# A change to a kernel

A Trainium2 kernel in raw Bass. Each change is traced through the code before it is run; then its result is given, and at the end why.

## The inputs

From the reference program:

~~~python
D_MODEL = 1024
BATCH = 1
SEQ = 1024
DEPTH = 1
DEC_BATCH = 8
DEC_SEQ = 4
PAST_LEN = 1024
PAGE_SIZE = 128
N_HEADS = 8
HEAD_DIM = 64
KV_HEADS = 4
ATT_WIDTH = N_HEADS * HEAD_DIM
IDX_HEADS = 8
IDX_DIM = 64
TOPK_MAX = 256
Q_BLOCK = 128
HG_HEADS = 4
HG_KDIM = 128
HG_VDIM = 128
HG_KWIDTH = HG_HEADS * HG_KDIM
HG_VWIDTH = HG_HEADS * HG_VDIM
HG_CHUNK = 64
D_FF = 2816
ROPE_THETA = 10000.0
NORM_EPS = 1e-6
_SEGMENTS = (ATT_WIDTH, KV_HEADS * HEAD_DIM, KV_HEADS * HEAD_DIM,
             IDX_HEADS * IDX_DIM, IDX_DIM, IDX_HEADS,
             HG_KWIDTH, HG_KWIDTH, HG_VWIDTH, HG_VWIDTH,
             D_MODEL, D_MODEL)
IN_COLS = sum(_SEGMENTS)
kernel_name = 'hybrid_dsa_hgrn2_macaron_step'
F32 = jnp.float32
~~~

The reference program's inputs, by name, type and shape:

~~~text
x_prompt: float32 [1, 1024, 1024]
x_sample: float32 [8, 4, 1024]
cache_k: float32 [1, 80, 128, 4, 64]
cache_v: float32 [1, 80, 128, 4, 64]
cache_idx_k: float32 [1, 80, 128, 64]
state_hgrn: float32 [1, 8, 4, 128, 128]
page_table: int32 [8, 8]
hg_lower_bound: float32 [2, 512]
ffn1_norm: float32 [1, 1024]
ffn1_w_gate: float32 [1, 1024, 2816]
ffn1_w_up: float32 [1, 1024, 2816]
ffn1_w_down: float32 [1, 2816, 1024]
mix_norm: float32 [1, 1024]
w_in: float32 [1, 1024, 5704]
q_norm: float32 [1, 64]
k_norm: float32 [1, 64]
hg_norm: float32 [1, 128]
w_branch_attn: float32 [1, 512, 1024]
w_branch_hgrn: float32 [1, 512, 1024]
w_out: float32 [1, 1024, 1024]
ffn2_norm: float32 [1, 1024]
ffn2_w_gate: float32 [1, 1024, 2816]
ffn2_w_up: float32 [1, 1024, 2816]
ffn2_w_down: float32 [1, 2816, 1024]
~~~

## The kernel

This version passes the check below. Parts that the changes do not touch are left out, as marked.

~~~python
import math
from contextlib import ExitStack
import numpy as np
import concourse.bass as bass
from concourse import mybir
from concourse.bass import DynSlice
F32 = mybir.dt.float32
F32R = mybir.dt.float32r
I32 = mybir.dt.int32
ACT = mybir.ActivationFunctionType
ALU = mybir.AluOpType
AX = mybir.AxisListType
P = 128
D = 1024
KD = D // P
# ... lines 16 to 18 left out
DB, DT = 8, 4
# ... lines 20 to 23 left out
TP = 1152
# ... lines 25 to 30 left out
UNIT = 1024
class Scope:
    retired = []
    def __init__(self, nc, tag):
        self.nc, self.tag, self.stack, self.sems, self.cleared = nc, tag, ExitStack(), [], []
        self.blocks = ExitStack()
# ... lines 37 to 41 left out
        for sem in self.cleared:
# ... lines 43 to 46 left out
    def sb(self, name, shape, dt=F32, side=None, align=32):
        return self.stack.enter_context(self.nc.sbuf_tensor(f"{self.tag}_{name}", shape, dt, side=side, align_bytes=align))
    def ps(self, name, shape, dt=F32):
        return self.stack.enter_context(self.nc.psum_tensor(f"{self.tag}_{name}", shape, dt))
    def sem(self, name):
        self.sems.append(self.nc.alloc_semaphore(name=f"{self.tag}_{name}"))
        return self.sems[-1]
# ... lines 54 to 56 left out
        for sem in Scope.retired:
# ... lines 58 to 63 left out
def idle_products(nc, out, ident, count):
    for _ in range(count):
        nc.tensor.matmul(out, ident[:, :], ident[:, :], start=True, stop=True)
RAW = 3
# ... lines 68 to 70 left out
def feed_forward(nc, tag, xT, hhi, hlo, gain, w_gate, w_up, w_down, ident, ones, x_in=None, gain_row=None, next_gain=None,
# ... lines 72 to 75 left out
    with Scope(nc, tag) as s:
        raw = s.sb("raw", [P, RAW, UNIT])
        whi = s.sb("whi", [P, 6, UNIT], F32R)
        wlo = s.sb("wlo", [P, 6, UNIT], F32R)
# ... lines 80 to 84 left out
        g = s.sb("gain", [P, KD])
# ... lines 86 to 103 left out
        w_hi_done, w_lo_done = s.sem("w_hi_done"), s.sem("w_lo_done")
# ... lines 105 to 138 left out
        def _(sp):
            def load(i, u, wait=True):
                if wait:
                    sp.wait_ge(w_lo_done, 6 * i + u - RAW + 1)
                if u < 4:
                    src = (wg, wu)[u % 2][:, :, DynSlice((2 * i + u // 2) * P, P)]
                    dst = raw[:, u % RAW, :].rearrange("p (k f) -> p k f", k=KD)
                else:
                    src = wd[DynSlice(2 * i + u - 4, 1)].rearrange("a p n -> (a p) n")
                    dst = raw[:, u % RAW, :]
                sp.dma_start(dst, src).then_inc(raw_loaded[u % RAW], 16)
# ... lines 150 to 280 left out
            def hi(i, u):
                if u < 4:
                    if not isinstance(i, int) or i:
                        act.wait_ge(gu_done, QS * i)
                elif not isinstance(i, int) or i:
                    act.wait_ge(down_done, OUTS_PER * i)
                act.wait_ge(raw_loaded[u % RAW], 32 * i + 16 * (u // RAW) + 16)
                nc.scalar.activation(whi[:, u, :], raw[:, u % RAW, :], ACT.Copy).then_inc(w_hi_done, 1)
# ... lines 289 to 384 left out
        def _(dve):
            steps = [0]
            def done(ins):
                ins.then_inc(step, 1)
                steps[0] += 1
                dve.wait_ge(step, steps[0])
# ... lines 391 to 415 left out
            def keep_y_lo(n):
                for h in range(2):
                    k = slice(h * HALF, (h + 1) * HALF)
                    dve.wait_ge(y_hi_kept, 2 * n + h + 1)
                    nc.vector.tensor_tensor(hlo[:, k, tokens(n)], dn[:, 2 + h, :].rearrange("p (a b) -> p a b", b=P)[
                        :, :, 0:width(n)], hhi[:, k, tokens(n)], ALU.subtract).then_inc(y_lo_kept, 1)
            def lo(u):
                dve.wait_ge(w_hi_done, u + 1)
                nc.vector.tensor_tensor(wlo[:, u, :], raw[:, u % RAW, :], whi[:, u, :], ALU.subtract).then_inc(w_lo_done, 1)
# ... lines 425 to 580 left out
        def _(pe):
# ... lines 582 to 628 left out
            def gate_up(i, q, between=None):
                c, b = q // 2, q % 2
                if c == 0:
                    pe.wait_ge(w_lo_done, 6 * i + 2 * b + 2)
# ... lines 633 to 650 left out
            def down(i, j):
                c, k = j // KD, j % KD
                if j == 0:
                    pe.wait_ge(w_lo_done, 6 * i + 6)
# ... lines 655 to 726 left out
HEADS, KV = 8, 4
CW = 256
# ... lines 729 to 736 left out
WS = 4
# ... lines 738 to 743 left out
def token_projections(nc, hhi, hlo, w_in, q_gain, k_gain, cos, sin, ident, qT_d, kT_d, qiT_d, kiT_d, wi_d, hv_d,
# ... lines 745 to 748 left out
    with Scope(nc, "tok") as s:
        raw = s.sb("raw", [P, 2, KD, CW])
        whi = s.sb("whi", [P, WS, KD, CW], F32R)
        wlo = s.sb("wlo", [P, WS, KD, CW], F32R)
# ... lines 753 to 766 left out
        proj = s.ps("proj", [P, 4, 512])
        turned = s.ps("turned", [P, 2, 4, P])
        w_loaded = [s.sem(f"w_loaded{n}") for n in range(2)]
        tables_in, table_in = s.sem("tables_in"), s.sem("table_in")
        w_hi_done, w_lo_done = s.sem("w_hi_done"), s.sem("w_lo_done")
# ... lines 772 to 790 left out
        def count(f, m):
# ... lines 792 to 794 left out
        wv = w_in[0].rearrange("(k p) f -> p k f", p=P)
        @block.sync
        def _(sp):
            def load(c):
                if c >= 2:
                    sp.wait_ge(w_lo_done, c - 1)
                w, at = width(c), CHUNKS[c][1]
                sp.dma_start(raw[:, c % 2, :, 0:w], wv[:, :, at:at + w]).then_inc(w_loaded[c % 2], 16)
# ... lines 803 to 807 left out
            sp.dma_start(table[:, :], page_table.rearrange("(a b) n -> a (b n)", a=1)).then_inc(table_in, 16)
# ... lines 809 to 812 left out
            for m in range(M):
# ... lines 814 to 840 left out
                if n == TT - 1 and turns(m):
                    sp.wait_ge(kept_done, count(turns, m + 1))
# ... lines 843 to 852 left out
        def _(pool):
            s.clear_retired(pool)
            for c in range(NC):
                w = width(c)
                pool.wait_ge(w_hi_done, c + 1)
                nc.gpsimd.tensor_tensor(wlo[:, c % WS, :, 0:w], raw[:, c % 2, :, 0:w], whi[:, c % WS, :, 0:w],
                                        ALU.subtract).then_inc(w_lo_done, 1)
        @block.tensor
        def _(pe):
# ... lines 862 to 872 left out
            for m in range(M):
                c, n = STEPS[m]
                w = width(c)
                if n == 0:
                    pe.wait_ge(w_lo_done, c + 1)
# ... lines 878 to 890 left out
        def _(act):
            def hi(c):
                w = width(c)
                act.wait_ge(w_loaded[c % 2], 16 * (c // 2) + 16)
                if c >= WS:
                    act.wait_ge(proj_done, STEPS.index((c - WS, TT - 1)) + 1)
                nc.scalar.activation(whi[:, c % WS, :, 0:w], raw[:, c % 2, :, 0:w], ACT.Copy).then_inc(w_hi_done, 1)
            def keep(m):
# ... lines 899 to 901 left out
                act.wait_ge(turn_done, count(turns, m + 1))
# ... lines 903 to 911 left out
                nc.scalar.activation(dst, src, ACT.Copy).then_inc(kept_done, 1)
            hi(0)
            hi(1)
            for m in range(M):
# ... lines 916 to 920 left out
                nc.scalar.activation(taken[:, m % 4, 0:w], proj[:, m % 4, 0:w], ACT.Copy).then_inc(take_done, 1)
                if normed(m):
                    act.wait_ge(take_done, m + 1)
                    nc.scalar.activation(sq[:, m % 2, :], taken[:, m % 4, :], ACT.Square).then_inc(sq_done, 1)
                    act.wait_ge(inv_done, count(normed, m + 1))
# ... lines 926 to 932 left out
        def _(dve):
            steps = [0]
            def done(ins):
                ins.then_inc(step, 1)
                steps[0] += 1
                dve.wait_ge(step, steps[0])
# ... lines 939 to 949 left out
            for m in range(M):
# ... lines 951 to 953 left out
                if normed(m):
                    dve.wait_ge(sq_done, count(normed, m + 1))
# ... lines 956 to 959 left out
                    dve.wait_ge(root_done, count(normed, m + 1))
# ... lines 961 to 963 left out
                    g = gains[:, 0 if kind(m) == "q" else 1, :].unsqueeze(1).broadcast_to([P, 4, HD])
# ... lines 965 to 968 left out
                if m >= 4:
                    dve.wait_ge(take_done, m + 1)
                    if turns(m - 4):
                        dve.wait_ge(turn_done, count(turns, m - 3))
# ... lines 973 to 978 left out
                elif kind(m) == "ki":
# ... lines 980 to 984 left out
                    nc.vector.tensor_scalar(out[:, slot, 2 * HD:2 * HD + HEADS], taken[:, slot, HD:HD + HEADS],
                                            float(HEADS) ** -0.5, None, ALU.mult).then_inc(out_done, 1)
# ... lines 987 to 995 left out
SLABS = TILES - 2 + 1
TOPK = 256
PAGES = 8
# ... lines 999 to 1002 left out
FLOOR = -3.0e38
MASKED = -1.0e30
N_POOL = 80
SLOTS = 4
def slab_width(s):
# ... lines 1008 to 1014 stand in the diff
        q_new = s.sb("q_new", [P, 4, NS])
        k_lo = s.sb("k_lo", [P, T], F32R)
        k_hi = s.sb("k_hi", [P, T], F32R)
        w = s.sb("w", [P, TILES, HEADS])
        w_rows = s.sb("w_rows", [P, 2])
# ... lines 1020 to 1030 left out
        turned = s.ps("turned", [P, 2, 512])
# ... lines 1032 to 1036 left out
        loads = [s.sem("q_new_in"), s.sem("kiT_in"), s.sem("w_in"), s.sem("w_rows_in"), s.sem("sel_in"), s.sem("floor_in")]
        q_new_in, kiT_in, w_in, w_rows_in, sel_in, floor_in = loads
# ... lines 1039 to 1045 left out
        steps = [(t, h) for t in range(2, TILES) for h in range(HEADS)]
        def split_lo(pool, t):
# ... lines 1048 to 1051 left out
            nc.gpsimd.tensor_tensor(q, q_raw[HD:P, :, :], q, ALU.subtract).then_inc(q_lo_done, 1)
            pool.wait_ge(q_lo_done, t - 1)
        @block.sync
        def _(sp):
            sp.dma_start(q_new[:, :, :], qiT_d[:, :, SEQ:T].rearrange("b p t -> p b t")).then_inc(q_new_in, 16)
            sp.dma_start(k_raw, kiT_d[0]).then_inc(kiT_in, 16)
            sp.dma_start(w[:, :, :], wi_d[0:SEQ].rearrange("(n p) h -> p n h", p=P)).then_inc(w_in, 16)
            for h in range(4):
# ... lines 1060 to 1065 stand in the diff
                for half in range(2):
                    for e in range(2):
                        sp.dma_start(q_raw[half * HD:(half + 1) * HD, :, :].rearrange("p (b e) t -> p e b t", e=2)[:, e],
                                     qiT_d[:, e * HD:(e + 1) * HD, t * P:(t + 1) * P].rearrange("b p t -> p b t")
                                     ).then_inc(q_in, 16)
        @block.gpsimd
        def _(pool):
# ... lines 1073 to 1078 stand in the diff
                if t + 2 < TILES:
                    split_lo(pool, t + 2)
                pool.wait_ge(head_added, HEADS * (t - 1))
                d = scores[:, t - 2, t * P:(t + 1) * P]
                nc.gpsimd.affine_select(out=d, in_=d, compare_op=ALU.is_ge, fill=FLOOR, base=0, pattern=[[-1, P]],
                                        channel_multiplier=1).then_inc(masked, 1)
        @block.tensor
        def _(pe):
            def turn(b):
                if b == 0:
                    pe.wait_ge(pages_in, 16 * DB * PAGES)
                else:
                    pe.wait_ge(past_lo_done, 2 * b)
                for x in range(2):
                    for g in range(4):
                        for half in range(2):
                            last = nc.tensor.matmul(turned[half * HD:(half + 1) * HD, x, g * PS:(g + 1) * PS],
                                                    pages[:, PAGES * b + 4 * x + g, :], ident[:, :], start=True, stop=True)
# ... lines 1097 to 1106 left out
            idle_products(nc, big[:, 0:P], ident, 36)
# ... lines 1108 to 1123 left out
            idle_products(nc, turned[:, 0, 0:P], ident, 16)
# ... lines 1125 to 1131 left out
            for a, (t, h) in enumerate(steps):
# ... lines 1133 to 1137 left out
                    pe.wait_ge(q_lo_done, t - 1)
                at = (a + 2) % 3 * 1024
                for x in range(0, (t + 1) * P, 512):
                    n = min(512, (t + 1) * P - x)
                    nc.tensor.matmul(big[:, at + x:at + x + n], q_both[:, t % 2, h, :], k_hi[:, x:x + n], start=True,
                                     stop=False)
# ... lines 1144 to 1149 stand in the diff
                nc.scalar.wait_ge(head_scored, HEADS * (t - 3))
            nc.scalar.activation(q_both[:, t % 2, :, :], q_raw[:, :, :], ACT.Copy).then_inc(q_hi_done, 1)
        @block.scalar
        def _(act):
            act.wait_ge(kiT_in, 16)
            nc.scalar.activation(k_hi[:, :], k_raw, ACT.Copy).then_inc(k_hi_done, 1)
            act.wait_ge(spread_done, 1)
            nc.scalar.activation(wide_hi[:, :], wide, ACT.Copy).then_inc(wide_hi_done, 1)
            for b in range(DB):
                for x in range(2):
                    cols = slice(x * 512, (x + 1) * 512)
                    act.wait_ge(page_turned, 2 * b + x + 1)
# ... lines 1162 to 1167 stand in the diff
            for half in range(2):
                nc.scalar.activation(relus[:, half, 0:SW], big[:, half * 1536:half * 1536 + SW], ACT.Relu,
                                     scale=HD ** -0.5).then_inc(sample_relu, 1)
            for a, (t, h) in enumerate(steps):
                if h == 0 and 3 <= t < TILES - 1:
                    split_hi(t + 1)
# ... lines 1174 to 1185 left out
        def _(dve):
# ... lines 1187 to 1192 left out
            nc.vector.tensor_tensor(wide_lo[:, :], wide, wide_hi[:, :], ALU.subtract
                                    ).then_inc(wide_lo_done, 1)
            for b in range(DB):
                for x in range(2):
                    cols = slice(x * 512, (x + 1) * 512)
                    dve.wait_ge(past_hi_done, 2 * b + x + 1)
                    nc.vector.tensor_tensor(past_lo[:, b % 2, cols], turned[:, x, :], past_hi[:, b % 2, cols],
                                            ALU.subtract).then_inc(past_lo_done, 1)
# ... lines 1201 to 1209 left out
            nc.vector.tensor_tensor(scores[:, SLABS - 1, PAST:SW], big[:, PAST:SW], floor[:, :], ALU.add
                                    ).then_inc(sample_done, 1)
            nc.vector.tensor_copy(scores[:, SLABS - 1, 0:PAST], big[:, 0:PAST]).then_inc(sample_done, 1)
            dve.wait_ge(w_in, 16)
            for a, (t, h) in enumerate(steps):
                dve.wait_ge(relu_done, a + 1)
                n = (t + 1) * P
                sc = scores[:, t - 2, 0:n]
                if h == 0:
                    i = nc.vector.tensor_scalar(sc, relus[:, a % 3, 0:n], w[:, t, 0:1], None, ALU.mult)
                else:
                    dve.wait_ge(head_added, a)
                    i = nc.vector.scalar_tensor_tensor(sc, relus[:, a % 3, 0:n], w[:, t, h:h + 1], sc, ALU.mult, ALU.add)
# ... lines 1223 to 1276 stand in the diff
                        page = sp.value_load(table[0:1, DynSlice(at, 1)], min_val=0, max_val=N_POOL - 1)
                        sp.dma_start(pages[:, DynSlice(at, 1), :].rearrange("p a d -> p (a d)"),
                                     cache_k[DynSlice(page, 1)].rearrange("a s d -> (a s) d")).then_inc(pages_in, 16)
            sections(sp, body)
# ... lines 1281 to 1299 stand in the diff
                            last = split_product(nc, proj[:, u, c, 0:w_c], whi[:, u, w], wlo[:, u, w], hhi[:, k, cols],
                                                 hlo[:, k, cols], k == 0, k == KD - 1)
                        last.then_inc(proj_done, 1)
            sections(pe, body)
        @block.scalar
        def _(act):
# ... lines 1306 to 1315 stand in the diff
                        cols, w_c = slice(CHUNK[c][0], CHUNK[c][0] + CHUNK[c][1]), CHUNK[c][1]
                        act.wait_ge(proj_done, 6 * pair + 3 * u + c + 1)
                        if kind == "forget":
                            nc.scalar.activation(stage[:, u, 1, cols], proj[:, u, c, 0:w_c], ACT.Sigmoid, scale=-1.0
                                                 ).then_inc(kept_done, 1)
                        func = ACT.Silu if kind == "silu" else ACT.Sigmoid
                        nc.scalar.activation(stage[:, u, 0, cols], proj[:, u, c, 0:w_c], func).then_inc(proj_read, 1)
                    if not last:
                        hi(u, pair + 1)
                    act.wait_ge(proj_read, 6 * pair + 3 * u + 3)
                    act.dma_start(feat_d[DynSlice(at + 2 * i + u, 1)].rearrange("a p t -> (a p) t"), stage[:, u, 0, :]
                                  ).then_inc(stage_stored[u], 16)
                    if kind == "forget":
# ... lines 1329 to 1336 stand in the diff
        @block.vector
        def _(dve):
            steps = [0]
            def count_all(r):
                for x in range(SLABS):
                    n = slab_width(x)
                    if x >= 2:
                        dve.wait_ge(passes, SLABS * r + x - 1)
                    flags = (over, equal)[x % 2]
                    nc.vector.tensor_scalar(flags[:, 0:n], scores[:, x, 0:n], thr[:, x:x + 1].bitcast(F32), None,
                                            ALU.is_ge, ALU.add, accum_out=count[:, x:x + 1]).then_inc(passes, 1)
                dve.wait_ge(passes, SLABS * (r + 1))
            def done(ins, at=None):
                ins.then_inc(step, 1)
# ... lines 1351 to 1374 stand in the diff
                done(nc.vector.tensor_scalar(over[:, 0:n], sc, t, None, ALU.is_gt, ALU.add, accum_out=count[:, x:x + 1]))
                done(nc.vector.tensor_scalar(count[:, x:x + 1], count[:, x:x + 1], -1.0, float(TOPK), ALU.mult, ALU.add))
                done(nc.vector.tensor_scalar(equal[:, 0:n], sc, t, None, ALU.is_equal))
                done(nc.vector.tensor_tensor_scan(rank[:, 0:n], equal[:, 0:n], equal[:, 0:n], 0.0, ALU.add, ALU.max))
                done(nc.vector.scalar_tensor_tensor(equal[:, 0:n], rank[:, 0:n], count[:, x:x + 1], equal[:, 0:n],
                                                    ALU.is_le, ALU.mult))
                done(nc.vector.scalar_tensor_tensor(over[:, 0:n], equal[:, 0:n], -1.0, over[:, 0:n], ALU.add, ALU.add))
                done(nc.vector.tensor_scalar(masks[:, x, 0:n], over[:, 0:n], -MASKED, None, ALU.mult))
def attention(nc, mixed_d, masks, pages, first_pages_in, table, qT_d, kT_d, v_prompt, v_sample, cache_k, cache_v, causal, own,
              ident, values_in):
# ... lines 1385 to 1387 left out
    with Scope(nc, "att") as s:
# ... lines 1389 to 1417 left out
        turned = s.ps("turned", [P, 2, 512])
        names = ("q_new", "k_new", "k0", "k1", "v", "v_new", "causal", "own")
        loaded = {n: s.sem(f"{n}_in") for n in names}
        pages_in = [s.sem(f"pages_in{n}") for n in range(SLOTS)]
# ... lines 1422 to 1436 left out
        hi_done, lo_done = s.sem("hi_done"), s.sem("lo_done")
        block = s.block()
        steps = [(i, h) for i in range(TILES) for h in range(HEADS)]
# ... lines 1440 to 1449 left out
        def load_pages(engine, cache, b, sems, which):
# ... lines 1451 to 1455 left out
        def load_values(engine, which, sems):
            for b in range(SLOTS):
                engine.wait_ge(page_turned, 4 * (DB - SLOTS + b + 1))
                load_pages(engine, cache_v, b, sems, which)
            for b in range(SLOTS, DB):
                engine.wait_ge(s_out, b - SLOTS + 1)
                load_pages(engine, cache_v, b, sems, which)
        @block.gpsimd
        def _(pool):
            s.clear_retired(pool)
            def split_q(i):
# ... lines 1467 to 1469 left out
                nc.gpsimd.tensor_copy(q_both[:, i % 2, :, :], q_raw[:, :, :]).then_inc(hi_done, 1)
                pool.wait_ge(hi_done, i + 3)
                lo = q_both[HD:P, i % 2, :, :]
                nc.gpsimd.tensor_tensor(lo, q_raw[HD:P, :, :], lo, ALU.subtract).then_inc(lo_done, 1)
                pool.wait_ge(lo_done, i + 3)
            for G in range(2):
                pool.wait_ge(loaded[f"k{G}"], 32)
                hi, lo = k_hi[:, 2 * G:2 * G + 2, :], k_lo[:, 2 * G:2 * G + 2, :]
                nc.gpsimd.tensor_copy(hi, k_raw[G]).then_inc(hi_done, 1)
                pool.wait_ge(hi_done, G + 1)
                nc.gpsimd.tensor_tensor(lo, k_raw[G], hi, ALU.subtract).then_inc(lo_done, 1)
# ... lines 1481 to 1486 left out
        def _(sp):
            for n, dst, src in (("q_new", q_new[:, :, :], qT_d[:, :, SEQ:T].rearrange("b p t -> p b t")),
                                ("k_new", k_new[:, :, :], kT_d[:, :, SEQ:T].rearrange("b p t -> p b t"))):
                sp.dma_start(dst, src).then_inc(loaded[n], 16)
            def load_q(i):
                t = tile(i)
                if i:
                    sp.wait_ge(lo_done, i + 2)
# ... lines 1495 to 1502 left out
            for G in range(2):
                for half in range(2):
                    sp.dma_start(k_raw[G][half * HD:(half + 1) * HD],
                                 kT_d[G, :, 0:SEQ].rearrange("(e p) t -> p e t", e=2)).then_inc(loaded[f"k{G}"], 16)
# ... lines 1507 to 1510 left out
            for n, dst, src in (("v", v[:, :, :], v_prompt.rearrange("(n p) d -> p n d", p=P)),
                                ("v_new", v_new[:, :], v_sample), ("own", own_sb[:, :, :], own),
                                ("causal", causal_sb[:, :], causal)):
                sp.dma_start(dst, src).then_inc(loaded[n], 16)
# ... lines 1515 to 1528 left out
        def _(pe):
            def turn(b):
                if b == 0:
                    pe.wait_ge(first_pages_in, 16 * SLOTS * PAGES)
                if b >= SLOTS:
                    pe.wait_ge(pages_in[b % SLOTS], 16 * PAGES * (b // SLOTS))
# ... lines 1535 to 1544 left out
            pe.wait_ge(loaded["k_new"], 16)
# ... lines 1546 to 1562 left out
            def score(a):
# ... lines 1564 to 1567 left out
                if h == 0:
                    pe.wait_ge(lo_done, i + 3)
# ... lines 1570 to 1595 left out
            pe.wait_ge(loaded["v_new"], 16)
# ... lines 1597 to 1604 left out
            def mix_pages(share):
                b, share = divmod(share, PAGE_SHARES)
                if share == 0:
                    pe.wait_ge(pages_in[b % SLOTS], 16 * (PAGES * (DB // SLOTS - 1) + SP_PAGES * (b // SLOTS + 1)))
# ... lines 1609 to 1634 left out
            def mix(a):
                i, h = steps[a]
                t = tile(i)
                if a == 0:
                    pe.wait_ge(loaded["v"], 16)
# ... lines 1640 to 1670 left out
        def _(act):
            act.wait_ge(spread_done, 1)
            for b in range(DB):
                for G in range(2):
# ... lines 1675 to 1677 left out
                    nc.scalar.activation(past[:, b % 2, G, 512:1024], turned[:, 1, :], ACT.Copy).then_inc(high_kept, 1)
# ... lines 1679 to 1692 left out
            act.wait_ge(lo_done, 2)
# ... lines 1694 to 1728 left out
        def _(dve):
            nc.vector.memset(wide[:, :], 0.0).then_inc(zeroed, 1)
            dve.wait_ge(zeroed, 1)
            dve.wait_ge(loaded["q_new"], 16)
            nc.vector.tensor_copy(spread(wide[:, :]), q_new[:, :, :].rearrange("p h (b j) -> p b h j", j=DT)
                                  ).then_inc(spread_done, 1)
            for b in range(DB):
                for G in range(2):
# ... lines 1737 to 1739 left out
                    nc.vector.tensor_copy(past[:, b % 2, G, 0:512], turned[:, 0, :]).then_inc(low_kept, 1)
# ... lines 1741 to 1746 left out
            dve.wait_ge(loaded["own"], 16)
# ... lines 1748 to 1756 left out
            def masked_scores(a):
# ... lines 1758 to 1765 left out
                if t == 1 and h == 0:
                    dve.wait_ge(loaded["causal"], 16)
# ... lines 1768 to 1781 left out
            for a in range(len(steps) + 5):
                if a >= 11 and (a - 3) % HEADS == 0:
# ... lines 1784 to 1792 left out
                    for G in range(2):
# ... lines 1794 to 1796 left out
                        nc.vector.tensor_tensor(dst, src, w.broadcast_to([P, 2, 2, HD]), ALU.mult).then_inc(heads_done, 1)
                if 0 < a < len(steps):
                    masked_scores(a)
                if 2 <= a <= len(steps) + 1:
# ... lines 1801 to 1804 left out
                    nc.vector.tensor_copy(probsT[:, a % 2, 0:n, :],
                                          turned[:, 0, 0:n * P].rearrange("p (a b) -> p a b", b=P)).then_inc(low_ready, 1)
HG = 4
LEVELS = [64, 32, 16, 8, 4, 2, 1]
NL = len(LEVELS) + 1
LATE = NL - 2
UW = SEQ // 2 + NS
def recurrence(nc, mixed_d, feat_d, hv_d, state_in, state_prompt, state_sample, bound, hg_gain, resets, level_masks,
# ... lines 1813 to 1815 left out
    with Scope(nc, "hg") as s:
# ... lines 1817 to 1834 left out
        S = s.sb("S", [P, 2, P])
# ... lines 1836 to 1844 left out
        masks = s.sb("masks", [P, (NL - 1) * HD + P])
# ... lines 1846 to 1851 left out
        gain = s.sb("gain", [P, 2])
        pairs = s.ps("pairs", [P, RING, 512])
        o_ps = s.ps("o_ps", [P, 512])
        turned = s.ps("turned", [P, 512])
# ... lines 1856 to 1885 left out
        def wait(engine, sem, value):
            if not isinstance(value, int) or value > 0:
                engine.wait_ge(sem, value)
# ... lines 1889 to 1935 left out
        def _(sp):
# ... lines 1937 to 1950 left out
            def load_hv(h, u):
# ... lines 1952 to 1956 left out
                if u == 1:
                    sp.dma_start(hv[0:NS, TILES, :], hv_d[SEQ:T, DynSlice(P * h, P)]).then_inc(hv_loaded[u], 16)
# ... lines 1959 to 1961 left out
            def load_state(h):
                wait(sp, o_done, TT * h)
                sp.dma_start(st[:, :, :], state_in[DynSlice(h, 1)].rearrange("a k b v -> (a k) b v")).then_inc(st_loaded, 16)
# ... lines 1965 to 1979 left out
            sp.dma_start(masks[:, :], level_masks).then_inc(masks_in, 16)
            sp.dma_start(gain[:, 0:1], hg_gain).then_inc(gain_in, 16)
# ... lines 1982 to 2056 left out
        def _(act):
# ... lines 2058 to 2080 left out
            def decays(h, u, passes):
                U = 2 * h + u
                lo = COLS[u].start
                for n in passes:
                    act.wait_ge(dist_ready, LATE * U + max(n, 1))
                    if n == 0:
# ... lines 2087 to 2090 left out
                        for c in range(TILES // 2):
                            end = lo + (c + 1) * P
# ... lines 2093 to 2124 left out
            def keep_kd(h, n):
# ... lines 2126 to 2132 left out
                nc.scalar.activation(kdT[0:w, n % 2, :], kd_ps[0:w, 0:P], ACT.Copy).then_inc(kdT_ready, 1)
            def keep_o(h, n):
                w = P if n < TILES else NS
                act.wait_ge(o_done, TT * h + n + 1)
                nc.scalar.activation(oT[:, tile(n)], o_ps[:, 0:w], ACT.Copy).then_inc(o_kept, 1)
# ... lines 2138 to 2182 left out
        def _(dve):
# ... lines 2184 to 2187 left out
            nc.vector.tensor_tensor(lb_in[:, 0, :], lb_in[:, 0, :], lmax[:, :], ALU.subtract).then_inc(bound_step, 1)
            nc.vector.tensor_tensor(lb_in[:, 1, :], lb_in[:, 1, :], lmax[:, :], ALU.subtract).then_inc(bound_step, 1)
# ... lines 2190 to 2391 left out
            nc.vector.tensor_scalar(gain[:, 1:2], gain[:, 0:1], float(P) ** -0.5, None, ALU.mult).then_inc(gain_ready, 1)
# ... lines 2393 to 2398 left out
        def _(pe):
# ... lines 2400 to 2411 left out
            def turn(h, n):
# ... lines 2413 to 2415 left out
                nc.tensor.transpose(kd_ps[0:w, :], kd[:, tile(n)], ident[:, :]).then_inc(kd_turned, 1)
# ... lines 2417 to 2502 left out
def load_branch_weights(engine, w_attn, w_hgrn, raw, w_loaded, n, u):
# ... lines 2504 to 2506 left out
    for g in range(2):
        for G in range(2):
            engine.dma_start(halves[g * HD:(g + 1) * HD, 0, 2 * G:2 * G + 2, :], wa[g][:, G, :, DynSlice(n * P, P)]
                             ).then_inc(w_loaded[u], 16)
    engine.dma_start(halves[:, 1, :, :], wr[:, :, DynSlice(n * P, P)]).then_inc(w_loaded[u], 16)
def merge(nc, xT, x_in, mixed_d, feat_d, w_attn, w_hgrn, w_out, raw, w_loaded, ident):
    RING = 3
    with Scope(nc, "merge") as s:
# ... lines 2515 to 2518 left out
        whi = s.sb("whi", [P, 2, UNIT], F32R)
        wlo = s.sb("wlo", [P, 2, UNIT], F32R)
        branch = s.sb("branch", [P, RING, 2, CH])
        gates = s.sb("gates", [P, 2, 2, CH])
        both = s.sb("both", [P, 2, CH])
# ... lines 2524 to 2528 left out
        w_hi_done, w_lo_done = s.sem("w_hi_done"), s.sem("w_lo_done")
# ... lines 2530 to 2573 left out
        def _(pool):
            s.clear_retired(pool)
            def body(kind, i, pair, first):
                for u in range(2):
                    if first:
                        continue
                    pool.wait_ge(w_lo_done, 2 * pair + u - 1)
                    if kind == 0:
                        load_branch_weights(pool, w_attn, w_hgrn, raw, w_loaded, 2 * i + u, u)
                    else:
                        pool.dma_start(raw[:, u, :].rearrange("p (k f) -> p k f", k=KD), wo[:, :, DynSlice((2 * i + u) * P, P)]
                                       ).then_inc(w_loaded[u], 16)
            pairs(pool, body)
        @block.scalar
        def _(act):
            def hi(u):
                nc.scalar.activation(whi[:, u, :], raw[:, u, :], ACT.Copy).then_inc(w_hi_done, 1)
            for n, (c, j) in enumerate(parts):
                act.wait_ge(branch_in[n % RING], 16 * (n // RING) + 16)
                nc.scalar.activation(part_of(bhi, c, j), branch[:, n % RING, :, :], ACT.Copy).then_inc(b_hi_done, 1)
                if n in (0, 5):
                    act.wait_ge(w_loaded[n // 5], 80)
                    hi(n // 5)
            with act.Fori(1, 4) as i:
                for u in range(2):
                    act.wait_ge(w_loaded[u], 80 * i + 80)
                    act.wait_ge(ps_done, 6 * i + 3 * u - 3)
                    hi(u)
            for u in range(2):
                act.wait_ge(w_loaded[u], 16 + 320)
                act.wait_ge(ps_done, 24 - 3 * (1 - u))
                hi(u)
            with act.Fori(1, 4) as i:
                for u in range(2):
                    act.wait_ge(w_loaded[u], 16 * i + 16 + 320)
# ... lines 2609 to 2611 left out
        def _(dve):
            def lo(u, pair):
                dve.wait_ge(w_hi_done, 2 * pair + u + 1)
                nc.vector.tensor_tensor(wlo[:, u, :], raw[:, u, :], whi[:, u, :], ALU.subtract).then_inc(w_lo_done, 1)
            def gate(i, u, c, first):
# ... lines 2617 to 2631 left out
                nc.vector.tensor_tensor(lo_, both[:, y % 2, :], hi, ALU.subtract).then_inc(m_lo_done, 1)
# ... lines 2633 to 2672 left out
        def _(pe):
            def body(kind, i, pair, first):
                for u in range(2):
                    pe.wait_ge(w_lo_done, 2 * pair + u + 1)
                    for c in range(NCH):
                        y = 3 * u + c
                        cols = slice(c * CH, (c + 1) * CH)
                        if kind == 0:
                            if not (first and y < 2):
                                pe.wait_ge(gated, 12 * i + 2 * y - 2)
                            for m in range(2):
                                for k in range(4):
                                    if first and u == 0 and k % 2 == 0:
                                        pe.wait_ge(b_lo_done, 4 * c + 2 * m + k // 2 + 1)
                                    w = slice((4 * m + k) * P, (4 * m + k + 1) * P)
                                    last = split_product(nc, ps[:, y % 2, m, 0:CH], whi[:, u, w], wlo[:, u, w],
                                                         bhi[:, 4 * m + k, cols], blo[:, 4 * m + k, cols], k == 0, k == 3)
                            last.then_inc(ps_done, 1)
                        else:
                            if first or (u == 0):
                                pe.wait_ge(m_lo_done, 18 + c + 4)
                            if not (first and y < 3):
                                pe.wait_ge(out_added, 6 * i + y - 2)
                            for k in range(KD):
                                w = slice(k * P, (k + 1) * P)
                                last = split_product(nc, out_ps[:, y % 3, 0:CH], whi[:, u, w], wlo[:, u, w],
                                                     mhi[:, k, cols], mlo[:, k, cols], k == 0, k == KD - 1)
                            last.then_inc(out_done, 1)
            idle_products(nc, out_ps[:, 3, 0:P], ident, 14)
            body(0, 0, 0, True)
            with pe.Fori(1, 4) as i:
                body(0, i, i, False)
            body(1, 0, 4, True)
            with pe.Fori(1, 4) as i:
                body(1, i, i + 4, False)
# ... lines 2708 to 2710 left out
def build(nc, a, o):
# ... lines 2712 to 2717 left out
    cache_k, cache_v = (a[n][0].rearrange("n s h d -> n s (h d)") for n in ("cache_k", "cache_v"))
    Scope.retired = []
    with Scope(nc, "core") as s:
        ident = s.sb("ident", [P, P])
        ones = s.sb("ones", [P, P])
        table = s.sb("table", [1, DB * PAGES], I32)
        w_loaded, x_in = [s.sem(f"w_loaded{u}") for u in range(2)], s.sem("x_in")
        values_in = [s.sem(f"values_in{n}") for n in range(SLOTS)]
        idx_pages_in, first_pages_in = s.sem("idx_pages_in"), s.sem("first_pages_in")
        with Scope(nc, "front") as front:
            hhi = front.sb("hhi", [P, KD, TP], F32R, side="right", align=512)
            hlo = front.sb("hlo", [P, KD, TP], F32R, side="right", align=512)
            with Scope(nc, "x1") as x1:
                xT = x1.sb("xT", [P, KD, T], align=512)
                feed_forward(nc, "ff1", xT, hhi, hlo, None, a["ffn1_w_gate"], a["ffn1_w_up"], a["ffn1_w_down"], ident, ones,
                             x_in=(a["x_prompt"], a["x_sample"]), gain_row=a["ffn1_norm"][0], next_gain=a["mix_norm"],
                             constants=a["t_ident"], x_out=scratch["x"])
            with Scope(nc, "proj") as proj:
                with Scope(nc, "fetch") as fetch:
                    idx_pages = fetch.sb("idx_pages", [P, DB * PAGES, HD])
                    token_projections(nc, hhi, hlo, a["w_in"], a["q_norm"], a["k_norm"], a["t_cos"], a["t_sin"], ident,
                                      scratch["qT"], scratch["kT"], scratch["qiT"], scratch["kiT"], scratch["wi"],
                                      scratch["hv"], rows["k_prompt"], rows["k_sample"], rows["v_prompt"], rows["v_sample"],
# ... lines 2741 to 2753 stand in the diff
        with Scope(nc, "rear") as rear:
            xT = rear.sb("xT", [P, KD, T], align=512)
            with Scope(nc, "join") as join:
                w_raw = join.sb("w_raw", [P, 2, UNIT], side="right")
                w_attn, w_hgrn = a["w_branch_attn"][0], a["w_branch_hgrn"][0]
                def load_first(engine):
                    for u in range(2):
                        load_branch_weights(engine, w_attn, w_hgrn, w_raw, w_loaded, u, u)
                recurrence(nc, scratch["mixed"], scratch["feat"], scratch["hv"],
# ... lines 2763 to 2765 left out
                           a["t_resets"], a["t_levels"], ident, ones, xT, scratch["x"], x_in, w_raw, load_first)
                merge(nc, xT, x_in, scratch["mixed"], scratch["feat"], w_attn, w_hgrn, a["w_out"][0], w_raw, w_loaded, ident)
            hhi = rear.sb("hhi", [P, KD, TP], F32R, side="right", align=512)
            hlo = rear.sb("hlo", [P, KD, TP], F32R, side="right", align=512)
            feed_forward(nc, "ff2", xT, hhi, hlo, a["ffn2_norm"], a["ffn2_w_gate"], a["ffn2_w_up"], a["ffn2_w_down"], ident,
# ... lines 2771 to 2777 left out
def shape_tables():
# ... lines 2779 to 2786 left out
    same = row[:, None] % NS == row[None, :] % NS
# ... lines 2788 to 2791 left out
    resets = np.broadcast_to(np.where(start, 0.0, 1.0)[None, :], (P, T))
# ... lines 2793 to 2824 left out
~~~

## The check

Each version is built for the chip and then run in the instruction-level simulator with its race detector on. The run must end, and the outputs must be finite and agree with the reference within bounds. A version can fail by a data race, a semaphore race, a deadlock, NaN or inf, wrong values, a read of memory that it has not written, or a refusal by the build. The simulator fills memory that was never written with NaN and refuses most reads of bytes that still belong to an earlier tile.

## Change 1, to the kernel above

~~~diff
--- before.py
+++ after.py
@@ -1008,7 +1008,17 @@
     return (s + 3) * P if s < SLABS - 1 else SW
 def spread(wide):
     return wide.rearrange("p (b c) -> p b c", c=PADB)[:, :, 0:P].rearrange("p b (h t) -> p b h t", t=NS)[:, :, :, 0:DT]
-def index_scores(nc, scores, qiT_d, kiT_d, wi_d, pages, pages_in, same_token, new_floor, ident):
+class FirstWeights:
+    def __init__(self, scope):
+        self.raw = scope.sb("sel_raw", [P, 2, UNIT], side="right", align=512)
+        self.whi = scope.sb("sel_whi", [P, 2, UNIT], F32R, side="right", align=512)
+        self.wlo = scope.sb("sel_wlo", [P, 2, UNIT], F32R, side="right", align=512)
+        self.loaded = [scope.sem(f"sel_loaded{n}") for n in range(2)]
+        self.hi_done, self.lo_done = scope.sem("sel_hi_done"), scope.sem("sel_lo_done")
+    def load(self, engine, w_in, col, u):
+        engine.dma_start(self.raw[:, u, :].rearrange("p (k f) -> p k f", k=KD),
+                         w_in[0].rearrange("(k p) f -> p k f", p=P)[:, :, DynSlice(col, P)]).then_inc(self.loaded[u], 16)
+def index_scores(nc, scores, qiT_d, kiT_d, wi_d, pages, pages_in, same_token, new_floor, ident, first, weights):
     with Scope(nc, "idx") as s:
         q_raw = s.sb("q_raw", [P, HEADS, P])
         q_both = s.sb("q_both", [P, 2, HEADS, P], F32R)
@@ -1060,6 +1070,8 @@
                 sp.dma_start(w_rows[NS * h:NS * (h + 1), :], wi_d[SEQ:T, 2 * h:2 * h + 2]).then_inc(w_rows_in, 16)
             sp.dma_start(sel[:, :], same_token).then_inc(sel_in, 16)
             sp.dma_start(floor[:, :], new_floor).then_inc(floor_in, 16)
+            for u in range(2):
+                first.load(sp, weights, SECTIONS[0][1] + u * P, u)
             for t in range(2, TILES):
                 if t >= 3:
                     sp.wait_ge(q_lo_done, t - 2)
@@ -1073,6 +1085,11 @@
             s.clear_retired(pool)
             pool.wait_ge(k_hi_done, 1)
             nc.gpsimd.tensor_tensor(k_lo[:, :], k_raw, k_hi[:, :], ALU.subtract).then_inc(k_lo_done, 1)
+            for u in range(2):
+                pool.wait_ge(first.hi_done, u + 1)
+                nc.gpsimd.tensor_tensor(first.wlo[:, u, :], first.raw[:, u, :], first.whi[:, u, :], ALU.subtract
+                                        ).then_inc(first.lo_done, 1)
+            pool.wait_ge(first.lo_done, 2)
             for t in range(2, 4):
                 split_lo(pool, t)
             for t in range(2, TILES):
@@ -1144,6 +1161,7 @@
                     last = nc.tensor.matmul(big[:, at + x:at + x + n], q_both[:, t % 2, h, :], k_lo[:, x:x + n],
                                             start=False, stop=True)
                 last.then_inc(head_scored, 1)
+            idle_products(nc, turned[:, 0, 0:P], ident, 28)
         def split_hi(t):
             nc.scalar.wait_ge(q_in, 64 * (t - 1))
             if t >= 4:
@@ -1162,6 +1180,9 @@
                     if b >= 2:
                         act.wait_ge(seq_scored, b - 1)
                     nc.scalar.activation(past_hi[:, b % 2, cols], turned[:, x, :], ACT.Copy).then_inc(past_hi_done, 1)
+                if b in (3, 4):
+                    act.wait_ge(first.loaded[b - 3], 16)
+                    nc.scalar.activation(first.whi[:, b - 3, :], first.raw[:, b - 3, :], ACT.Copy).then_inc(first.hi_done, 1)
             for t in range(2, 4):
                 split_hi(t)
             act.wait_ge(seq_scored, DB)
@@ -1223,54 +1244,49 @@
                 i.then_inc(head_added, 1)
 SECTIONS = [("silu", 1608, 2, 0), ("silu", 3144, 2, 4), ("forget", 2120, 2, 8), ("gate", 3656, 8, 16)]
 FEATS = 32
-def select_keys_and_project(nc, scores, masks, hhi, hlo, w_in, feat_d, table, pages, pages_in, cache_k):
+def select_keys_and_project(nc, scores, masks, hhi, hlo, w_in, feat_d, table, pages, pages_in, cache_k, first):
     with Scope(nc, "sel") as s:
-        raw = s.sb("raw", [P, 2, UNIT], align=512)
-        whi = s.sb("whi", [P, 2, UNIT], F32R)
-        wlo = s.sb("wlo", [P, 2, UNIT], F32R)
+        raw, whi, wlo = first.raw, first.whi, first.wlo
         stage = s.sb("stage", [P, 2, 2, T])
         over = s.sb("over", [P, SW], mybir.dt.bfloat16)
         equal = s.sb("equal", [P, SW], mybir.dt.bfloat16)
         rank = s.sb("rank", [P, SW])
         count = s.sb("count", [P, SLABS])
-        bits = s.sb("bits", [P, SLABS], I32)
-        cand = s.sb("cand", [P, SLABS], I32)
         flip = s.sb("flip", [P, SLABS], I32)
-        gain = s.sb("gain", [P, SLABS], I32)
-        bit = s.sb("bit", [P, SLABS], I32)
-        bitf = s.sb("bitf", [P, SLABS])
+        drop = s.sb("drop", [P, SLABS], I32)
+        ahead = s.sb("ahead", [P, SLABS], I32)
+        bitf = s.sb("bitf", [P, 32])
+        bit = s.sb("bit", [P, 32], I32)
         thr = s.sb("thr", [P, SLABS], I32)
         proj = s.ps("proj", [P, 2, NCH, 512])
-        w_loaded = [s.sem(f"w_loaded{n}") for n in range(2)]
-        w_hi_done, w_lo_done = s.sem("w_hi_done"), s.sem("w_lo_done")
+        w_loaded, w_hi_done, w_lo_done = first.loaded, first.hi_done, first.lo_done
+        bits_set = s.sem("bits_set")
         proj_done, proj_read, kept_done = s.sem("proj_done"), s.sem("proj_read"), s.sem("kept_done")
         stage_stored = [s.sem(f"stage_stored{n}") for n in range(2)]
         step, passes = s.sem("step"), s.sem("passes")
         block = s.block()
-        wv = w_in[0].rearrange("(k p) f -> p k f", p=P)
         pairs_before = [sum(x[2] for x in SECTIONS[:n]) for n in range(len(SECTIONS) + 1)]
         stored_per = {"silu": 1, "forget": 2, "gate": 1}
         stored_before = [sum(x[2] * stored_per[x[0]] for x in SECTIONS[:n]) for n in range(len(SECTIONS) + 1)]
         def sections(engine, body, peel_last=False):
             for n, (_, _, pairs, _) in enumerate(SECTIONS):
-                first = 0
+                begin = 0
                 end = pairs - 1 if peel_last and n == len(SECTIONS) - 1 else pairs
                 if n == 0:
                     body(0, 0, 0, True)
-                    first = 1
-                with engine.Fori(first, end) as i:
+                    begin = 1
+                with engine.Fori(begin, end) as i:
                     body(n, i, i + pairs_before[n], False)
             if peel_last:
                 body(len(SECTIONS) - 1, end, end + pairs_before[-2], False, True)
         @block.sync
         def _(sp):
-            def body(n, i, pair, first):
+            def body(n, i, pair, at_first):
                 kind, col, _, at = SECTIONS[n]
                 for u in range(2):
-                    if not first:
+                    if not at_first:
                         sp.wait_ge(w_lo_done, 2 * pair + u - 1)
-                    sp.dma_start(raw[:, u, :].rearrange("p (k f) -> p k f", k=KD), wv[:, :, DynSlice(col + (2 * i + u) * P, P)]
-                                 ).then_inc(w_loaded[u], 16)
+                        first.load(sp, w_in, col + (2 * i + u) * P, u)
                 if n == len(SECTIONS) - 1:
                     for g in range(4):
                         at = 4 * i + g
@@ -1281,19 +1297,22 @@
         @block.gpsimd
         def _(pool):
             s.clear_retired(pool)
-            def body(n, i, pair, first):
-                for u in range(2):
+            for n in range(31):
+                nc.gpsimd.memset(bitf[:, n:n + 1], float(1 << (30 - n))).then_inc(bits_set, 1)
+            nc.gpsimd.memset(bitf[:, 31:32], 0.0).then_inc(bits_set, 1)
+            def body(n, i, pair, at_first):
+                for u in range(0 if not at_first else 2, 2):
                     pool.wait_ge(w_hi_done, 2 * pair + u + 1)
                     nc.gpsimd.tensor_tensor(wlo[:, u, :], raw[:, u, :], whi[:, u, :], ALU.subtract).then_inc(w_lo_done, 1)
             sections(pool, body)
         @block.tensor
         def _(pe):
-            def body(n, i, pair, first):
+            def body(n, i, pair, at_first):
                 for u in range(2):
                     pe.wait_ge(w_lo_done, 2 * pair + u + 1)
                     for c in range(NCH):
                         cols, w_c = slice(CHUNK[c][0], CHUNK[c][0] + CHUNK[c][1]), CHUNK[c][1]
-                        if not first:
+                        if not at_first:
                             pe.wait_ge(proj_read, 6 * pair + 3 * u + c - 5)
                         for k in range(KD):
                             w = slice(k * P, (k + 1) * P)
@@ -1306,10 +1325,10 @@
             def hi(u, pair):
                 act.wait_ge(w_loaded[u], 16 * pair + 16)
                 nc.scalar.activation(whi[:, u, :], raw[:, u, :], ACT.Copy).then_inc(w_hi_done, 1)
-            def body(n, i, pair, first, last=False):
+            def body(n, i, pair, at_first, last=False):
                 kind, _, _, at = SECTIONS[n]
                 for u in range(2):
-                    if not first:
+                    if not at_first:
                         stored = stored_before[n] + stored_per[kind] * i
                         act.wait_ge(stage_stored[u], 16 * stored)
                     for c in range(NCH):
@@ -1329,8 +1348,6 @@
                         act.wait_ge(kept_done, 6 * i + 3 * u + 3)
                         act.dma_start(feat_d[DynSlice(at + 4 + 2 * i + u, 1)].rearrange("a p t -> (a p) t"),
                                       stage[:, u, 1, :]).then_inc(stage_stored[u], 16)
-            hi(0, 0)
-            hi(1, 0)
             sections(act, body, True)
             for u in range(2):
                 act.wait_ge(stage_stored[u], 16 * stored_before[-1])
@@ -1351,24 +1368,21 @@
                 steps[0] += 1
                 dve.wait_ge(step, steps[0] if at is None else at)
             done(nc.vector.memset(thr[:, :], 0))
-            done(nc.vector.memset(bits[:, :], 0))
-            done(nc.vector.memset(bit[:, :], 1 << 30))
-            done(nc.vector.memset(bitf[:, :], float(1 << 30)))
             count_all(0)
             done(nc.vector.tensor_scalar(flip[:, :], count[:, :], TOPK - 0.5, -1.0, ALU.is_ge, ALU.add))
-            base, per = steps[0], 7
+            dve.wait_ge(bits_set, 32)
+            done(nc.vector.tensor_copy(bit[:, :], bitf[:, :]))
+            done(nc.vector.tensor_tensor(thr[:, :], flip[:, :], bit[:, 0:1].broadcast_to([P, SLABS]), ALU.bitwise_xor))
+            base, per = steps[0], 3
             with dve.Fori(0, 31) as r:
                 at = [per * r + (base + 1 + n) for n in range(per)]
-                done(nc.vector.tensor_tensor(cand[:, :], bits[:, :], bit[:, :], ALU.bitwise_or), at[0])
-                done(nc.vector.tensor_tensor(thr[:, :], cand[:, :], flip[:, :], ALU.bitwise_xor), at[1])
+                done(nc.vector.tensor_tensor(ahead[:, :], thr[:, :], bit[:, DynSlice(r + 1, 1)].broadcast_to([P, SLABS]),
+                                             ALU.bitwise_xor), at[0])
                 count_all(r + 1)
-                done(nc.vector.tensor_scalar(gain[:, :], count[:, :], TOPK - 0.5, None, ALU.is_ge), at[2])
-                done(nc.vector.tensor_tensor(gain[:, :], gain[:, :], bitf[:, :], ALU.mult), at[3])
-                done(nc.vector.tensor_tensor(bits[:, :], bits[:, :], gain[:, :], ALU.bitwise_or), at[4])
-                done(nc.vector.tensor_scalar(bit[:, :], bit[:, :], 1, None, ALU.logical_shift_right), at[5])
-                done(nc.vector.tensor_scalar(bitf[:, :], bitf[:, :], 0.5, None, ALU.mult), at[6])
+                done(nc.vector.scalar_tensor_tensor(drop[:, :], count[:, :], TOPK - 0.5,
+                                                    bitf[:, DynSlice(r, 1)].broadcast_to([P, SLABS]), ALU.is_lt, ALU.mult), at[1])
+                done(nc.vector.tensor_tensor(thr[:, :], ahead[:, :], drop[:, :], ALU.bitwise_xor), at[2])
             steps[0] = base + per * 31
-            done(nc.vector.tensor_tensor(thr[:, :], bits[:, :], flip[:, :], ALU.bitwise_xor))
             for x in range(SLABS):
                 n = slab_width(x)
                 sc, t = scores[:, x, 0:n], thr[:, x:x + 1].bitcast(F32)
@@ -2741,13 +2755,14 @@
                                       rows["idx_k_prompt"], rows["idx_k_sample"], table, a["page_table"], idx_pages,
                                       idx_pages_in, a["cache_idx_k"])
                     scores = proj.sb("scores", [P, SLABS, SW], side="right")
+                    first = FirstWeights(proj)
                     index_scores(nc, scores, scratch["qiT"], scratch["kiT"], scratch["wi"], idx_pages, idx_pages_in,
-                                 a["t_same_token"], a["t_new_floor"], ident)
+                                 a["t_same_token"], a["t_new_floor"], ident, first, a["w_in"])
                 mix = Scope(nc, "mix").__enter__()
                 masks = mix.sb("masks", [P, SLABS, SW], mybir.dt.bfloat16)
                 pages = mix.sb("pages", [P, SLOTS * PAGES, KV * HD])
                 select_keys_and_project(nc, scores, masks, hhi, hlo, a["w_in"], scratch["feat"], table, pages, first_pages_in,
-                                        cache_k)
+                                        cache_k, first)
         attention(nc, scratch["mixed"], masks, pages, first_pages_in, table, scratch["qT"], scratch["kT"], rows["v_prompt"],
                   rows["v_sample"], cache_k, cache_v, a["t_causal"], a["t_own"], ident, values_in)
         mix.__exit__(None, None, None)
~~~

### Trace

1. Hunks in order.
   - New `FirstWeights`: `sel_raw`, `sel_whi`, `sel_wlo`, each [P,2,1024] on the right side of scope `proj`; four semaphores; a `load` helper.
   - `index_scores` takes `first, weights`. SP adds two loads, Pool two subtractions, PE 28 idle products into `turned`, ACT two copies after b = 3 and b = 4.
   - `select_keys_and_project` drops its own raw/whi/wlo, `bits`, `cand`, `gain`. It adds `drop`, `ahead`, 32-column `bit`/`bitf`, and `bits_set`.
   - SP, Pool and ACT skip the weight loads and splits of pair 0. `first` is renamed `at_first` in the bodies, and `begin` in `sections`.
   - The DVE bit search is rewritten with 3 steps per trip.
   - The caller builds `FirstWeights(proj)` and passes it on.

2. The early loads. SP calls `first.load(sp, weights, SECTIONS[0][1] + u * P, u)`, so columns 1608 and 1736. The old pair 0 read `col + (2 * i + u) * P` with i = 0, which gives the same columns. `weights` is `a["w_in"]`, indexed `[0]` in `load` as before. `SECTIONS` is a module name read at call time. Each `loaded[u]` reaches 16, from one DMA each.

3. ACT in idx: does `act.wait_ge(first.loaded[b - 3], 16)` hang? The printed SP lines before those loads contain no wait, and the first SP wait (`q_lo_done`, t >= 3) comes after. ACT then writes `first.whi[:, 0]` and `[:, 1]`, taking `hi_done` to 1 and 2.

4. Pool now waits for `first.hi_done` before `split_lo(2)`. Could ACT at b = 3 or 4 depend on `split_lo`? ACT needs `page_turned` and `seq_scored`. The printed PE turn waits on `pages_in` and `past_lo_done`; DVE's `past_lo` waits on `past_hi_done`. `k_lo` is issued on Pool before the new waits. `q_lo_done` is waited on by SP and inside the PE `steps` loop, later in both programs. No cycle shows in the printed lines; PE lines 1108 to 1123 are left out. Pool's added lines end with `pool.wait_ge(first.lo_done, 2)`.

5. PE idle products at the end write `turned[:, 0, 0:P]`. Who still reads that bank? ACT reads it into `past_hi` and DVE into `past_lo`. The sequence scoring that consumes `past_lo` precedes the `steps` loop, and the existing `idle_products(nc, turned[:, 0, 0:P], ident, 16)` already stands before that loop. The final ones are later on PE. During the loop ACT reads `big`, and `turned` is a separate tensor of whole banks (2 × 2 KiB). No other engine touches it then. If `proj` in `sel` reuses these banks, its first writer is PE too, and the Trainium skill's page on TensorE states that matmuls complete in program order; the readers wait on `proj_done`.

6. Space in idx, bytes per partition, where known: hhi and hlo 73,728; scores about 7 × 1028 × 4 = 28,784; idx_pages 16,384; ident, ones and table 1,280; new buffers 24,576; q_raw and q_both 12,288; q_new 512; k_lo and k_hi 8,448; w 256; past_hi and past_lo about 16,384; relus 12,336. That is about 195,000 against about 212,992. `wide_hi`, `wide_lo` and a few others are in left-out lines; with PADB near 128 they add about 8.5 KB. The exact total cannot be formed. In `sel` the same 24,576 bytes only change owner.

7. Allocation order. `scores` and then the three buffers are right-side in `proj`; `fetch` and `idx` use the left. `mix` opens on the left and outlives `proj`, as before. Right-side frees stay last-in first-out.

8. Handover to `sel`. On entry loaded = 16 each, hi_done = 2, lo_done = 2.
   - PE pair 0 waits `w_lo_done` 1 and 2: met.
   - SP pair 0: the `first.load` line sits inside `if not at_first`, so nothing is loaded twice. Pair 1, u = 0 waits `w_lo_done` >= 1, which means raw[0] has been consumed. `lo` follows `hi`, so ACT's read is over too.
   - ACT pair 0 calls `hi(0, 1)` in its u = 0 half, waiting for 16*1+16 = 32, after all `proj_done` waits of u = 0, so PE is off whi/wlo[0]. hi_done becomes 3.
   - Pool pair 0: `range(2, 2)` is empty. Pair 1 waits 2*1+0+1 = 3: matches, and wlo[0] is free by the same chain.
   - Last pair 15: SP waits 30+u-1; Pool waits 31 and 32; PE waits 31 and 32. ACT's peeled body skips `hi`. All totals are reached.
   The removed `hi(0, 0)` and `hi(1, 0)` carried only waits on `w_loaded` 16, now made in idx.

9. Semaphore lifetime. The four belong to `proj`, which exits after `sel`, so no `clear_retired` in idx or sel can take them. Part of the Scope body is left out; scope `core` likewise holds semaphores without a block of its own.

10. Bit tables. Pool writes bitf[n] = 2^(30-n) for n 0..30 and bitf[31] = 0: 31 + 1 = 32 increments. DVE has `dve.wait_ge(bits_set, 32)` before reading, so every increment is needed. All are Pool completions; powers of two are exact in fp32 and convert exactly to int32.

11. DVE counts. memset 1, flip 2, copy 3, xor 4, so base = 4. Trip r waits 3r+5, 3r+6, 3r+7. r = 0: 5, 6, 7; r = 15: 50, 51, 52; r = 30: 95, 96, 97. After it, steps = 4 + 93 = 97. Matches. `count_all(r + 1)` waits `passes` SLABS*(r+2) before `drop` reads `count` and before `thr` is rewritten. `ahead` is waited on before its use and next written after the `thr` wait.

12. Is the search the same? Invariant: thr = flip ^ (bits | bit_r). `ahead` = thr ^ bit_{r+1}; if count < 255.5, `drop` = 2^(30-r) and the xor takes bit r out; otherwise 0. Next thr = flip ^ (bits' | bit_{r+1}). At r = 30, bit[31] = 0 leaves flip ^ bits, the old final value, so the removed last xor is covered. Slices `r + 1` reach 31 and `r` reaches 30, inside 32 columns. The flipped case works because xor commutes with flip = -1.

13. Operands. The xors are all int32, and the skill says raw-bit XOR is exact. `scalar_tensor_tensor` takes fp32 inputs with an int32 output of 0 or 2^k, exact. All is SBUF, starting at partition 0. `.broadcast_to([P, SLABS])` of a [P,1] slice is a zero-step free dim. Reading `thr` through `.bitcast(F32)` is unchanged. Every removed name (`bits`, `cand`, `gain`, `wv`) has no remaining printed use.

14. Weighing. The counts, values and buffer handovers all close. The riskiest new access is SP's overwrite of `raw[:, 0]` for pair 1, closed by `sp.wait_ge(w_lo_done, 2 * pair + u - 1)` with lo_done counted from idx. The residual risk is the unseen part of the idx space and the left-out Scope code. The forecast is a pass.

Verdict before the run: it passes the check (chance of passing: 87 in 100).

### Result

The version passed the check. It also gave the right result on a Trainium2 chip.

## Why change 1 passed

A near version failed with a data race:

~~~text
RaceCondition: Serialization hazard (Pool instruction with Q7 core 4 reading SBUF partitions 64-79 then Pool instruction with Q7 core 0 reading SBUF partitions 64-79): the earlier instruction is Pool instruction #100 and engine Pool is only synchronized with Pool instructions through #98 when the current instruction issues; two Q7 cores both reading, or both writing, the same 16 SBUF partitions at the same time can corrupt data and hang the Pool engine (seen on trn2 hardware). Make the Pool engine wait for the earlier instruction's completion before it issues the current one.
Earlier instruction:
[cut]
~~~

From that version to this one:

~~~diff
--- before.py
+++ after.py
@@ -1090,4 +1090,5 @@
                 nc.gpsimd.tensor_tensor(first.wlo[:, u, :], first.raw[:, u, :], first.whi[:, u, :], ALU.subtract
                                         ).then_inc(first.lo_done, 1)
+            pool.wait_ge(first.lo_done, 2)
             for t in range(2, 4):
                 split_lo(pool, t)
~~~

The weakest place is the Pool queue in `index_scores`. The two added subtractions read `first.raw[:, u, :]` and `first.whi[:, u, :]` from partition 0, so Q7 core 4 serves partitions 64-79. The next Pool work, `split_lo`, subtracts from `q_raw[HD:P, :, :]`, which starts at partition 64. Cores count from an operand's start, so core 0 serves 64-79 there. The GPSIMD page of the Trainium skill states that consecutive Pool instructions are no barrier between cores; the message states that two cores reading the same 16 partitions together can corrupt data and hang the engine.

`pool.wait_ge(first.lo_done, 2)` holds `split_lo` until both subtractions have completed. The earlier `k_lo` subtraction is covered too, since each core finishes its share of one instruction before starting the next.

The near version lacks only that line. Its run reports core 4, then core 0, on partitions 64-79, with instruction #100 not yet waited for. The message as shown names no source line; the u = 1 subtraction followed by the one in `split_lo` is the likely pair. Inside `split_lo`, `pool.wait_ge(q_lo_done, t - 1)` guards the return to operands that start at partition 0.

The trace in hindsight. The forecast was right, but the trace never examined the deciding hazard. Step 4 quotes `pool.wait_ge(first.lo_done, 2)` without saying what it guards, and no step maps Q7 cores onto `q_raw[HD:P, :, :]`. Step 14 names the SP reload of `raw` as the riskiest access instead.

Step 8 is false: "Last pair 15", "Pool waits 31 and 32". `SECTIONS` gives 2 + 2 + 2 + 8 = 14 pairs, so the last is 13: SP waits for 25 and 26, Pool and PE for 27 and 28. The chain still closes.

Steps 4, 5, 6 and 9 rest partly on left-out lines. The pass settles for the simulator the doubts about space, cycles and the semaphores' scope; the chip's result was right too.

To carry over. When a full-height Pool compute instruction is added next to one whose operands start at another partition, map the Q7 cores of each from its own start. Then look for a wait on the earlier one's completion, even if both only read the shared partitions.
